# A change to a kernel

A Trainium2 kernel in raw Bass. Each change is traced through the code before it is run; then its result is given, and at the end why.

## The inputs

From the reference program:

~~~python
D_MODEL = 1024
BATCH = 1
SEQ = 256
DEPTH = 2
A_HEADS = 8
A_HEAD_DIM = 64
A_LATENT = 128
IDX_HEADS = 8
IDX_DIM = 32
TOPK_MAX = 256
Q_BLOCK = 128
R_HEADS = 4
R_DK = 128
R_DV = 128
R_CHUNK = 128
CONV_WIDTH = 31
P_HEADS = 8
P_NKEYS = 128
P_EXPERTS = P_NKEYS * P_NKEYS
P_QDIM = 256
P_TOPK = 16
P_TOKEN_BLOCK = 128
EPS = 1e-6
IN_SIZES = (A_HEADS * A_HEAD_DIM,
            A_LATENT,
            IDX_HEADS * IDX_DIM,
            IDX_DIM,
            IDX_HEADS,
            R_HEADS * R_DK,
            R_HEADS * R_DK,
            R_HEADS * R_DV,
            R_HEADS * R_DV)
W_IN_COLS = sum(IN_SIZES)
MIX_WIDTH = A_HEADS * A_HEAD_DIM + R_HEADS * R_DV
kernel_name = 'hybrid_dsa_retention_conformer_peer'
_drawn_inputs = setup_inputs
def setup_inputs(seed: int = 0) -> dict:
    key = jax.random.key(seed)
    ks = iter(jax.random.split(key, 32))
    n_even = (DEPTH + 1) // 2
    n_odd = DEPTH // 2
    D = D_MODEL
    def nrm(shape, scale):
        return jax.random.normal(next(ks), shape, jnp.float32) * scale
    def gain(shape):
        return 1.0 + nrm(shape, 0.01)
    return {
        'x': nrm((BATCH, SEQ, D), 1.0),
        'mix_norm_e': gain((n_even, D)),
        'w_in': nrm((n_even, D, W_IN_COLS), D ** -0.5),
        'kv_norm': gain((n_even, A_LATENT)),
        'w_uk': nrm((n_even, A_HEADS, A_LATENT, A_HEAD_DIM), A_HEAD_DIM ** -0.5),
        'w_uv': nrm((n_even, A_HEADS, A_LATENT, A_HEAD_DIM), A_LATENT ** -0.5),
        'w_o': nrm((n_even, MIX_WIDTH, D), MIX_WIDTH ** -0.5),
        'mix_norm_o': gain((n_odd, D)),
        'conv_w1': nrm((n_odd, D, 2 * D), D ** -0.5),
        'conv_b1': nrm((n_odd, 2 * D), 0.01),
        'conv_dw': nrm((n_odd, CONV_WIDTH, D), CONV_WIDTH ** -0.5),
        'conv_dw_b': nrm((n_odd, D), 0.01),
        'conv_ln_g': gain((n_odd, D)),
        'conv_ln_b': nrm((n_odd, D), 0.01),
        'conv_w2': nrm((n_odd, D, D), D ** -0.5),
        'conv_b2': nrm((n_odd, D), 0.01),
        'ffn_norm': gain((DEPTH, D)),
        'peer_wq': nrm((DEPTH, D, P_HEADS * P_QDIM), D ** -0.5),
        'peer_keys': nrm((DEPTH, 2, P_NKEYS, P_QDIM // 2), (P_QDIM // 2) ** -0.5),
        'peer_u': nrm((DEPTH, P_EXPERTS, D), D ** -0.5),
        'peer_v': nrm((DEPTH, P_EXPERTS, D), D ** -0.5),
        'final_norm': gain((D,)),
    }
def setup_inputs(seed=0):
    import zlib
    import numpy as np
    out = dict(_drawn_inputs(seed))
    spreads = {}
    factors = {'kv_norm': 8.0,
     'mix_norm_o': 8.0,
     'conv_b1': 8.0,
     'conv_dw_b': 5.412,
     'conv_ln_g': 8.0,
     'conv_ln_b': 8.0,
     'conv_b2': 7.175,
     'ffn_norm': 8.0,
     'peer_wq': 3.087,
     'peer_keys': 3.084,
     'peer_u': 3.387,
     'peer_v': 3.053,
     'final_norm': 5.512}
    for name, (base, spread) in spreads.items():
        noise = np.random.default_rng([zlib.crc32(name.encode()), seed]).standard_normal(out[name].shape)
        drawn = base * np.exp(spread * noise) if base else spread * noise
        out[name] = __import__('jax').numpy.asarray(drawn.astype(out[name].dtype))
    for name, factor in factors.items():
        out[name] = (out[name] * factor).astype(out[name].dtype)
    return out
~~~

## The kernel

This version passes the check below. Parts that the changes do not touch are left out, as marked.

~~~python
import concourse.bass as bass
from concourse import mybir
from contextlib import ExitStack
import numpy as np
P = 128
D = 1024
KD = D // P
TILES = 2
SEQ = TILES * P
LAYERS = 2
A_HEADS, A_DIM, LATENT = 8, 64, 128
I_HEADS, I_DIM = 8, 32
TOPK = SEQ // 4
R_HEADS, R_D = 4, 128
TAPS = 31
HIST = TAPS - 1
P_HEADS, P_TOP = 8, 16
PICKS = P_HEADS * P_TOP
# ... lines 19 to 30 left out
RING = 16
# ... lines 32 to 38 left out
TAKEN = -(2.0 ** 127)
OFF = -1e30
LOWEST = -3e38
NORMS = [(0, 0), (0, 1), (1, 0), (1, 1), (2, 0), (3, 0), (2, 1), (3, 1), (4, 0), (4, 1)]
FIN = 8
GAIN_LOADS = [("norm", 0), ("norm", 2), ("norm", 4), ("bias", 0), ("norm", 5), ("norm", 6), ("bias", 1), ("norm", 7), ("norm", 8)]
# ... lines 45 to 54 stand in the diff
            order += [("q", 2, 6), ("q", 2, 7)]
        order += [("w1", p - 1, c) for c in range(2, KD)] + [("w2", p - 1, c) for c in range(4)]
# ... lines 57 to 62 stand in the diff
CONV_TAPS = [(1, 6), (1, 9), (1, 12), (1, 15), (2, 2), (2, 5), (2, 7), (2, 10),
             (2, 12), (2, 15), (3, 1), (3, 4), (3, 6), (3, 9), (3, 11), (3, 14)]
CP_DW, CP_BA, CP_BG, CP_DWB, CP_G, CP_B = 0, KD * TAPS, KD * TAPS + KD, KD * TAPS + 2 * KD, KD * TAPS + 3 * KD, KD * TAPS + 4 * KD
CP = CP_B + KD
def hybrid_decoder_trunk_kernel(nc, x, gains, w_in, kv_norm, uk_t, uv_w, w_o, rot, decay,
                                w1, chan, w2, b2, wq, keys_t, experts0, experts1, out):
    f32, u32 = mybir.dt.float32, mybir.dt.uint32
    ALU, ACT, AX = mybir.AluOpType, mybir.ActivationFunctionType, mybir.AxisListType
    ds = bass.ds
    wq_l = [wq[i, :, :, :] for i in range(LAYERS)]
    table = [experts0, experts1]
    ctx = ExitStack()
    with ctx:
        def sb(name, shape, dt=f32):
            return ctx.enter_context(nc.sbuf_tensor(name, shape, dt))
        def sem(name):
            return ctx.enter_context(nc.semaphore(name))
        ring = sb("ring", [P, RING, 2 * D])
        x_tok = sb("x_tok", [P, TILES, D])
        h_tok = sb("h_tok", [P, TILES, D])
        h_t = sb("h_t", [P, KD, P])
# ... lines 84 to 88 left out
        hc_t = sb("hc_t", [P, KD, P])
        z_t = hc_t
# ... lines 91 to 97 left out
        keys_sb = sb("keys_sb", [P, LAYERS, 2, P])
# ... lines 99 to 106 left out
        e12 = sb("e12", [P, 2, 2, P_TOP])
# ... lines 108 to 110 left out
        gates = sb("gates", [P, TILES, PICKS])
        eidx = sb("eidx", [P, TILES, PICKS], u32)
        idx_now = sb("idx_now", [P, 2, RING], u32)
        hb = sb("hb", [P, RING])
        ge = sb("ge", [P, RING])
        act_v = sb("act_v", [P, RING])
# ... lines 117 to 135 left out
        rel = [in_ring(I_HEADS * P * (t + 1)) for t in range(TILES)]
# ... lines 137 to 148 left out
        in_use = {(w_end - n * part) // (2 * D): job for n, job in ((4, ("rq", 1)), (2, ("rv", 1)), (1, ("rg", 1)), (0, None))}
# ... lines 150 to 156 left out
        rv = in_ring(TILES, R_HEADS * R_D)
        rg = in_ring(TILES, R_HEADS * R_D)
        uvw_sb = in_ring(A_HEADS * A_DIM)
        c_tok = in_ring(TILES, LATENT)
        c_t = in_ring(SEQ)
        wi = in_ring(TILES, I_HEADS)
# ... lines 163 to 165 left out
        score = in_ring(TILES, SEQ)
        decay_sb.append(ring_flat[:, dead_at:dead_at + R_HEADS * 2 * P].rearrange("p (h c) -> p h c", h=R_HEADS))
        assert at[0] <= RING * 2 * D, at[0]
        h_in = [conv_buf[:, t * D:(t + 1) * D].rearrange("p (k c) -> p k c", k=KD) for t in range(TILES)]
        mix_t = [h_in[0], h_in[0]]
        ki_w = h_t
# ... lines 172 to 175 left out
        ckv_raw = in_diag[:, 3 * SEQ:3 * SEQ + TILES * LATENT].rearrange("p (t c) -> p t c", t=TILES)
        mask = gate_sig[:, :, :].rearrange("p k c -> p (k c)").rearrange("p (t c) -> p t c", t=TILES)
# ... lines 178 to 188 left out
        side = ctx.enter_context(nc.psum_tensor("side", [P, 4, 512], f32))
        side_flat = side[:, :, :].rearrange("p b c -> p (b c)")
        ps_s = side[:, 0:2, :]
        ps_q = side[:, 0:2, 2 * P:4 * P]
        pm = ctx.enter_context(nc.psum_tensor("pm", [P, 4 * 512], f32))
        acc = [[side[:, 2, :], side[:, 3, :]], [pm[:, 1024:1536], pm[:, 1536:2048]]]
        x_loaded = [sem(f"x_loaded{t}") for t in range(TILES)]
        w_in_loaded = [sem(f"w_in_loaded{i}") for i in range(len(W_PARTS))]
        rot_loaded, uk_loaded, small_loaded, decay_loaded = sem("rot_loaded"), sem("uk_loaded"), sem("small_loaded"), sem("decay_loaded")
        const_ready = sem("const_ready")
        gain_loaded = [sem(f"gain_loaded{i}") for i in range(2)]
        norm_root, h_ready, h_t_ps, h_t_ready = sem("norm_root"), sem("h_ready"), sem("h_t_ps"), sem("h_t_ready")
        x_ready = sem("x_ready")
        bias_added = sem("bias_added")
        proj_ps = sem("proj_ps")
        proj_read = [sem(f"proj_read{b}") for b in range(4)]
        ckv_root, c_ready = sem("ckv_root"), sem("c_ready")
        idx_ps, rel_ready, score_ready, causal_ready = sem("idx_ps"), sem("rel_ready"), sem("score_ready"), sem("causal_ready")
        taken_ready, mask_ready = sem("taken_ready"), sem("mask_ready")
        rot_ready = sem("rot_ready")
        ki_copied = sem("ki_copied")
        rg_sig = sem("rg_sig")
        ret_s_ps, ret_s_ready, ret_ps = sem("ret_s_ps"), sem("ret_s_ready"), sem("ret_ps")
        gn_var, gn_rooted, b_ready, b_t_ps, b_t_ready = sem("gn_var"), sem("gn_rooted"), sem("b_ready"), sem("b_t_ps"), sem("b_t_ready")
        ql_ps, ql_ready = sem("ql_ps"), sem("ql_ready")
        logit_ps, logit_ready, expo_ready, prob_ready = sem("logit_ps"), sem("logit_ready"), sem("attn_exp"), sem("prob_ready")
        p_t_ps, p_t_ready, o_ps, o_ready, a_ps, a_ready = (sem(n) for n in ("p_t_ps", "p_t_ready", "o_ps", "o_ready", "a_ps", "a_ready"))
# ... lines 216 to 224 stand in the diff
            sem(n) for n in ("conv_steps", "mu_ps", "yc_ready", "ysq_ready", "var_ps", "root_ready", "u_ready", "zsig_ready", "z_ready"))
        w2_ps = sem("w2_ps")
        stored = sem("stored")
        block = ctx.enter_context(nc.Block())
        retention_ps = [side[:, 0:2, :], pm[:, 512:1536].rearrange("p (b c) -> p b c", b=2)]
        retained_ps = [side_flat[:, 1024:1536], pm[:, 1536:2048]]
# ... lines 231 to 247 left out
        def _(sp):
            for t in range(TILES):
# ... lines 250 to 262 left out
            def load_gain(kind, e):
                g = GAIN_LOADS.index((kind, e))
                if g >= 2:
                    user, of = GAIN_LOADS[g - 2]
                    of = max([of] + [n for n, first in SAME_GAIN.items() if user == "norm" and first == of])
                    sp.wait_ge(h_ready if user == "norm" else bias_added, of + 1)
                row = gains[NORMS[e][0]:NORMS[e][0] + 1, :] if kind == "norm" else b2
                sp.dma_start(gain[:, g % 2, :], row.broadcast_to([P, D])).then_inc(gain_loaded[g % 2], 16)
# ... lines 271 to 277 stand in the diff
            def load_chunks(kind, p, first, end):
                view = {"o": w_o, "q": wq_l[p // 2], "w1": w1, "w2": w2}[kind]
                for c in range(first, end):
                    n = CHUNKS.index((kind, p, c))
                    if n >= WBUF:
                        sp.wait_ge(*multiplied(n - WBUF))
                    else:
                        sp.wait_ge(ret_s_ready, 1)
                    sp.dma_start(wbuf[:, n % WBUF, :, :].rearrange("p k c -> p (k c)"), view[:, c, :]) \
                      .then_inc(w_loaded[n % WBUF], 16)
            load_gain("norm", 2)
            load_chunks("o", 0, 0, 2)
            sp.wait_ge(ql_ps, 2)
            sp.wait_ge(taken_ready, 2)
# ... lines 292 to 303 stand in the diff
            load_chunks("w2", 0, 0, 4)
            load_chunks("q", 2, 0, 2)
            load_gain("norm", 6)
            load_chunks("q", 2, 2, 6)
            load_gain("bias", 1)
            load_chunks("w1", 1, 0, 2)
            load_chunks("q", 2, 6, 8)
            load_chunks("w1", 1, 2, KD)
            load_gain("norm", 7)
            load_chunks("w2", 1, 0, 4)
            load_chunks("q", 3, 0, 2)
            load_gain("norm", 8)
            load_chunks("q", 3, 2, 8)
            for t in range(TILES):
                sp.wait_ge(h_ready, FIN + t + 1)
                sp.dma_start(out[t * P:(t + 1) * P, :], h_tok[:, t, :]).then_inc(stored, 16)
            sp.wait_ge(stored, 16 * TILES)
        @block.gpsimd
        def _(pool):
# ... lines 323 to 331 left out
            pool.tensor_tensor(ident2[:, :], ident[:, 0:HALF], ident[:, HALF:P], ALU.add).then_inc(const_ready, 1)
# ... lines 333 to 335 left out
                last = pool.tensor_copy(ki_w[:, k, :].rearrange("p (g c) -> p g c", g=4),
                                        w_part[0][:, k, c0:c0 + I_DIM].unsqueeze(1).broadcast_to([P, 4, I_DIM]))
            last.then_inc(ki_copied, 1)
            for t in range(TILES):
                s = P * (t + 1)
                for src, ready, fill, done in ((score, score_ready, MASKED, causal_ready), (mask, taken_ready, OFF, mask_ready)):
                    pool.wait_ge(ready, t + 1)
                    pool.affine_select(out=src[:, t, 0:s], in_=src[:, t, 0:s], compare_op=ALU.is_ge, fill=fill,
                                       base=P * t, pattern=[[-1, s]], channel_multiplier=1).then_inc(done, 1)
# ... lines 345 to 354 stand in the diff
                            .then_inc(idx_copied, 1)
                        pool.wait_ge(idx_copied, i * 2 + (r0 + 1))
                        for r in range(RING):
                            freed = r0 * RING + r + 1
                            pool.wait_ge(v_multiplied, i * (2 * RING) + freed)
                            if p == 0 and half == 0 and r in in_use:
                                if in_use[r]:
                                    pool.wait_ge(proj_ps, job_of(*in_use[r]) + 1)
                                else:
                                    pool.wait_ge(b_t_ready, 2)
                            if r >= AHEAD:
                                pool.wait_ge(gathered[r - AHEAD], i * 32 + 16 * (r0 + 1))
                            elif p or half:
                                pool.wait_ge(gathered[r - AHEAD + RING], i * 32 + 16 * r0)
                            pool.sem_inc(may_gather, 1)
                            pool.indirect_dma_start(ring[:, r, :], None, table[layer],
                                                    bass.IndirectOffsetOnAxis(idx_now[:, half, r:r + 1], 0)) \
                                .then_inc(gathered[r], 16)
            pool.wait_ge(a_ready, 2)
            for p in range(2 * LAYERS):
                gathers(p)
        @block.scalar
        def _(act):
            def norm(e):
                t = NORMS[e][1]
                if e < 2:
                    act.wait_ge(x_loaded[t], 16)
                else:
                    act.wait_ge(x_ready, X_OF_NORM[e])
# ... lines 384 to 386 left out
            def keep_h_t(e, dst):
                act.wait_ge(h_t_ps, e + 1)
                act.copy(dst, norm_at(e).rearrange("p (k c) -> p k c", k=KD)).then_inc(h_t_ready, 1)
# ... lines 390 to 392 left out
            keep_h_t(0, h_in[0])
            keep_h_t(1, h_in[1])
# ... lines 395 to 463 left out
            keep_probs(0)
            keep_latent_sums(0)
            root_of_group_norm(0)
            keep_qa(1)
            keep_attended(0)
# ... lines 469 to 485 stand in the diff
                for b in range(RING // BATCH):
                    n0 = p * PICKS + b * BATCH
                    c = slice(b * BATCH, (b + 1) * BATCH)
                    act.wait_ge(dots_ready, i * RING + (n0 + BATCH))
                    act.activation(ge[:, c], hb[:, c], ACT.Gelu)
                    act.drain()
                    for j in range(BATCH):
                        r = b * BATCH + j
                        last = act.activation(act_v[:, r:r + 1], ge[:, r:r + 1], ACT.Copy,
                                              scale=gates[:, t, ds(i * RING + r, 1)])
                    last.then_inc(act_ready, BATCH)
                    act.drain()
                    act.wait_ge(v_multiplied, i * RING + (RING + n0 - BATCH))
# ... lines 499 to 520 left out
            def conv_beside(t, i, b):
                if (i, b) in CONV_GATES:
                    gate_of_glu(t, CONV_GATES.index((i, b)))
                elif (i, b) == (4, 0):
                    conv_square(t)
                elif (i, b) == (4, 1):
                    conv_root(t)
                elif (i, b) == (4, 2):
                    conv_swish(t)
                elif (i, b) == (5, 1):
                    norm(2 * t + 5)
# ... lines 532 to 553 stand in the diff
                    if i >= 6 and b == 0:
                        keep_queries(p + 1, i - 6)
                    if i >= 6 and b == 3:
                        gate_exps(p + 1, i - 6)
                if p > 1:
                    if (i, b) == (0, 0):
                        keep_queries(p, 2)
                    if (i, b) == (0, 3):
                        gate_exps(p, 2)
                    if (i, b) == (1, 1):
                        keep_queries(p, 3)
                    if (i, b) == ((4, 3) if p == 2 else (2, 1)):
                        gate_exps(p, 3)
# ... lines 567 to 574 left out
            keep_query(0, 0, 0)
            keep_probs(1)
            gate_exps(0, 0, (0,))
            keep_latent_sums(1)
            keep_query(0, 0, 1)
            keep_attended(1)
            gate_exps(0, 0, (1,))
# ... lines 582 to 585 left out
            for i in range(8):
                expert_round(0, i, lambda b: first_beside(i, b))
                if i == 0:
                    gate_exps(0, 1)
# ... lines 590 to 596 left out
        def _(dve):
            def norm(e):
# ... lines 599 to 602 left out
                g = GAIN_LOADS.index(("norm", SAME_GAIN.get(e, e)))
                dve.wait_ge(gain_loaded[g % 2], 16 * (g // 2 + 1))
                dve.scalar_tensor_tensor(out=h_tok[:, t, :], in0=x_tok[:, t, :], scalar=rstd[:, e:e + 1],
                                         in1=gain[:, g % 2, :], op0=ALU.mult, op1=ALU.mult).then_inc(h_ready, 1)
            dve.sem_inc(s_read, 2)
# ... lines 608 to 611 left out
            for t in range(TILES):
# ... lines 613 to 615 left out
                dve.scalar_tensor_tensor(out=c_tok[:, t, :], in0=ckv_raw[:, t, :], scalar=c_rstd[:, t:t + 1],
                                         in1=kvg, op0=ALU.mult, op1=ALU.mult).then_inc(c_ready, 1)
            def rotary(t, j):
# ... lines 619 to 624 left out
                for a in range(2):
                    dve.tensor_tensor(rot_cos[:, a, :, :], ps[:, :, a, :], cos, ALU.mult)
                    last = dve.tensor_tensor(rot_sin[:, a, :, :], ps[:, :, 1 - a, :], sin, ALU.mult)
# ... lines 628 to 630 left out
                dve.tensor_tensor(rqk[:, j, :, 1, tok], rot_cos[:, 1, :, :], rot_sin[:, 1, :, :], ALU.add).then_inc(rot_ready, 1)
                dve.drain()
            def swish_of_retention(t):
                n = job_of("rg", t)
                dve.wait_ge(rg_sig, t + 1)
                dve.tensor_tensor(rg[:, t, :], pm[:, (n % 4) * 512:(n % 4) * 512 + 512], rg[:, t, :], ALU.mult) \
                    .then_inc(proj_read[n % 4], 1)
            def index_scores(t):
# ... lines 639 to 641 left out
                dve.tensor_tensor(heads_rel, heads_rel, wi[:, t, :].unsqueeze(2).broadcast_to([P, I_HEADS, s]), ALU.mult)
                dve.drain()
                dve.tensor_reduce(score[:, t, 0:s], rel[t].rearrange("p (h s) -> p s h", h=I_HEADS), AX.X, ALU.add) \
                   .then_inc(score_ready, 1)
            def take_top(t):
# ... lines 647 to 653 left out
                dve.tensor_scalar(mask[:, t, 0:s], score[:, t, 0:s], TAKEN, OFF, ALU.not_equal, ALU.mult).then_inc(taken_ready, 1)
            def decay_scores(t):
# ... lines 656 to 658 left out
                dve.tensor_tensor(s_t[t].rearrange("p (b h) c -> p b h c", b=2),
                                  retention_ps[t][:, :, 0:2 * w].rearrange("p b (h c) -> p b h c", h=2),
                                  decay_sb[t].rearrange("p (b h) c -> p b h c", b=2), ALU.mult).then_inc(ret_s_ready, 1)
            def group_norm(t):
                ps = retained_ps[t]
                of_tile = slice(t * R_HEADS, (t + 1) * R_HEADS)
# ... lines 665 to 672 left out
                dve.reciprocal(gn_rstd[:, of_tile], gn_root[:, of_tile])
                dve.drain()
                for h in range(R_HEADS):
                    g = t * R_HEADS + h
                    dve.tensor_scalar(b_tok[t][:, h * R_D:(h + 1) * R_D], ps[:, h * R_D:(h + 1) * R_D],
                                      gn_mv[:, g, 0:1], gn_rstd[:, g:g + 1], ALU.subtract, ALU.mult)
            def gate_retained(t):
                dve.drain()
                dve.tensor_tensor(b_tok[t], b_tok[t], rg[:, t, :], ALU.mult).then_inc(b_ready, 1)
            def logits(t):
# ... lines 683 to 686 left out
                dve.scalar_tensor_tensor(out=lg, in0=logits_at[t].rearrange("p (h s) -> p h s", h=A_HEADS),
                                         scalar=A_DIM ** -0.5, in1=mask[:, t, 0:s].unsqueeze(1).broadcast_to([P, A_HEADS, s]),
                                         op0=ALU.mult, op1=ALU.add)
# ... lines 690 to 693 left out
            def probs(t):
# ... lines 695 to 697 left out
                dve.tensor_reduce(row_sum, lg, AX.X, ALU.add)
# ... lines 699 to 701 left out
                dve.tensor_tensor(lg, lg, row_inv.unsqueeze(2).broadcast_to([P, A_HEADS, s]), ALU.mult).then_inc(prob_ready, 1)
                dve.drain()
            def add_projected(t, c):
                dve.wait_ge(wo_ps, 4 * t + c + 1)
                xs = x_tok[:, t, c * WCOLS:(c + 1) * WCOLS]
                dve.tensor_tensor(xs, xs, wo_at[t][c], ALU.add).then_inc(projected_added, 1)
# ... lines 708 to 726 left out
            def heads_step(p, i, n, pair=(0, 1)):
                t = p % 2
                both = [(b, j) for b in pair for j in range(2)]
                side = {(b, j): ps_s[:, b, j * P:(j + 1) * P] for b, j in both}
                flat = {b: cand[:, b, :, :].rearrange("p a b -> p (a b)") for b in pair}
                if n == 0:
                    read_scores(p, i, pair, both, side)
                elif n == 1:
                    make_candidates(pair, both)
                elif n == 2:
                    take_best(pair, flat)
                elif n == 3:
                    match_picks(pair)
                else:
                    put_picks(p, t, i, pair)
            def heads(p, i, pair=(0, 1)):
                for n in range(5):
# ... lines 744 to 750 stand in the diff
                dve.drain()
                for b, j in both:
                    dve.max_index(top_i[:, b, j, 0:8], top_v[:, b, j, 0:8], side[b, j])
                    last = dve.match_replace(rest[:, b, j, :], top_v[:, b, j, 0:8], side[b, j], LOWEST)
                    if j:
                        last.then_inc(s_read, 1)
                dve.drain()
            def make_candidates(pair, both):
# ... lines 759 to 761 left out
                for b in pair:
                    dve.tensor_tensor(cand[:, b, :, :], top_v[:, b, 0, :].unsqueeze(2).broadcast_to([P, P_TOP, P_TOP]),
                                      top_v[:, b, 1, :].unsqueeze(1).broadcast_to([P, P_TOP, P_TOP]), ALU.add)
# ... lines 765 to 767 left out
            def take_best(pair, flat):
# ... lines 769 to 780 left out
                for b in pair:
                    dve.tensor_scalar(lead[:, b, :], best_v[:, b, :], best_v[:, b, 0:1], None, ALU.subtract).then_inc(lead_ready, 1)
# ... lines 783 to 785 left out
            def match_picks(pair):
# ... lines 787 to 791 left out
                    dve.tensor_tensor(onehot[:, b, :, :, :], best_ab[:, b, :, :].unsqueeze(3).broadcast_to([P, 2, P_TOP, P_TOP]),
                                      iota16[:, :].unsqueeze(1).unsqueeze(1).broadcast_to([P, 2, P_TOP, P_TOP]), ALU.is_equal)
                dve.drain()
                for b in pair:
                    dve.tensor_tensor(onehot[:, b, :, :, :], onehot[:, b, :, :, :],
                                      top_i[:, b, :, :].unsqueeze(2).broadcast_to([P, 2, P_TOP, P_TOP]), ALU.mult)
# ... lines 798 to 804 stand in the diff
                    dve.tensor_reduce(e12[:, b, :, :], onehot[:, b, :, :, :], AX.X, ALU.add)
                    dve.tensor_scalar(gates[:, t, ds(i * (2 * P_TOP) + b * P_TOP, P_TOP)], expo[:, b, :],
                                      expo_sum[:, b:b + 1], None, ALU.mult)
# ... lines 808 to 814 stand in the diff
                rounds = PICKS // RING
                for r in range(RING):
                    if between:
                        between(r)
                    dve.wait_ge(gathered[r], i * 16 + 16 * (p * rounds + 1))
                    dve.scalar_tensor_tensor(out=ring[:, r, 0:D], in0=ring[:, r, 0:D], scalar=1.0, in1=h_tok[:, t, :],
                                             op0=ALU.mult, op1=ALU.mult, accum_out=hb[:, r:r + 1]).then_inc(dots_ready, 1)
            def close_sum(p):
                t = p % 2
                dve.wait_ge(v_multiplied, RING + (p + 1) * PICKS)
                for i in range(2):
                    rows = slice(i * HALF, (i + 1) * HALF)
                    for c in range(2):
                        xs = x_tok[rows, t, c * COLS:(c + 1) * COLS]
                        dve.tensor_tensor(xs, xs, acc[i][c][rows, :], ALU.add)
                dve.drain()
                for i in range(2):
                    rows, others = slice(i * HALF, (i + 1) * HALF), slice((1 - i) * HALF, (2 - i) * HALF)
                    for c in range(2):
                        xs = x_tok[rows, t, c * COLS:(c + 1) * COLS]
                        last = dve.tensor_tensor(xs, xs, acc[i][c][others, :], ALU.add)
# ... lines 836 to 843 left out
            def conv_glu(t, c):
                dve.wait_ge(sig_ready, t * KD + c + 1)
                dve.scalar_tensor_tensor(out=glu[:, c, HIST:HIST + P], in0=pm[:, c % 2 * 512:c % 2 * 512 + P],
                                         scalar=chan_sb[:, CP_BA + c:CP_BA + c + 1], in1=gate_sig[:, c % 4, :],
                                         op0=ALU.add, op1=ALU.mult).then_inc(glu_ready, 1)
            def conv_taps(t, q, s):
                for w in range(s * 8, min(s * 8 + 8, TAPS)):
                    for c in range(2 * q, 2 * q + 2):
                        src, dst = glu[:, c, w:w + P], y_t[:, c, :]
                        tap = chan_sb[:, CP_DW + c * TAPS + w:CP_DW + c * TAPS + w + 1]
                        if w == 0:
                            dve.wait_ge(glu_ready, 2 + t * KD + c + 1)
                            step = dve.tensor_scalar(dst, src, tap, chan_sb[:, CP_DWB + c:CP_DWB + c + 1], ALU.mult, ALU.add)
                        else:
                            dve.wait_ge(conv_steps, (4 * t + q) * 2 * TAPS + 2 * (w - 1) + c % 2 + 1)
                            step = dve.scalar_tensor_tensor(out=dst, in0=src, scalar=tap, in1=dst, op0=ALU.mult, op1=ALU.add)
# ... lines 860 to 864 left out
            def conv_norm(t):
# ... lines 866 to 868 left out
                dve.tensor_tensor(y_t[:, :, :], y_t[:, :, :], rstd_y[:, :].unsqueeze(1).broadcast_to([P, KD, P]), ALU.mult)
                dve.drain()
                for c in range(KD):
                    last = dve.tensor_scalar(y_t[:, c, :], y_t[:, c, :], chan_sb[:, CP_G + c:CP_G + c + 1],
                                             chan_sb[:, CP_B + c:CP_B + c + 1], ALU.mult, ALU.add)
                last.then_inc(u_ready, 1)
            def conv_gate(t):
                dve.wait_ge(zsig_ready, t + 1)
                dve.tensor_tensor(z_t[:, :, :], z_t[:, :, :], y_t[:, :, :], ALU.mult).then_inc(z_ready, 1)
            def conv_out(t):
                g = GAIN_LOADS.index(("bias", t))
                dve.wait_ge(gain_loaded[g % 2], 16 * (g // 2 + 1))
                dve.tensor_tensor(x_tok[:, t, :], x_tok[:, t, :], gain[:, g % 2, :], ALU.add).then_inc(bias_added, 1)
                dve.drain()
                for c in range(4):
                    dve.wait_ge(w2_ps, 4 * t + c // 2 * 2 + 2)
                    xs = x_tok[:, t, c * WCOLS:(c + 1) * WCOLS]
                    dve.tensor_tensor(xs, xs, pm[:, c * WCOLS:(c + 1) * WCOLS], ALU.add)
# ... lines 887 to 891 left out
            heads(0, 0, (0,))
            heads(0, 0, (1,))
            rotary(1, 0)
            decay_scores(1)
            group_norm(1)
# ... lines 897 to 919 stand in the diff
                if (i, r) in CONV_GLUS:
                    conv_glu(t, CONV_GLUS.index((i, r)))
                if (i, r) in CONV_TAPS:
                    n = CONV_TAPS.index((i, r))
                    conv_taps(t, n // 4, n % 4)
# ... lines 925 to 928 left out
                if (i, r) == (4, 14):
                    conv_gate(t)
                if (i, r) == (5, 6):
                    conv_out(t)
                if (i, r) == (5, 10):
# ... lines 934 to 940 stand in the diff
                    norm(2 * p + 2)
                if p > 1:
                    if i == 0 and r in (9, 11, 13, 15):
                        heads_step(p, 2, (r - 9) // 2)
                    if (i, r) == (1, 2):
                        heads_step(p, 2, 4)
                    at = ((4, 6), (4, 8), (4, 12), (4, 15), (5, 3)) if p == 2 else ((2, 1), (2, 3), (2, 5), (2, 7), (2, 12))
                    if (i, r) in at:
                        heads_step(p, 3, at.index((i, r)))
                if p < 3:
                    conv_beside(p - 1, i, r)
                    if i >= 6 and r in (9, 11, 13, 15):
                        heads_step(p + 1, i - 6, (r - 9) // 2)
                    if (i, r) == (7, 2):
                        heads_step(p + 1, 0, 4)
# ... lines 956 to 967 left out
        def _(pe):
# ... lines 969 to 974 left out
            def product(dst, lhs, rhs):
                for k in range(KD):
                    last = pe.matmul(dst, lhs(k), rhs(k), start=(k == 0), stop=(k == KD - 1))
                return last
            pe.sem_inc(v_multiplied, RING)
# ... lines 980 to 983 left out
            def project(kind, t, before_last=None):
# ... lines 985 to 990 left out
                if kind == "ckv":
                    product(ps[:, 0:LATENT], lambda k: h[:, k, :], lambda k: w[:, k, 0:LATENT])
                    c0 = C_WI - C_CKV
                    last = product(ps[:, LATENT:LATENT + I_HEADS], lambda k: h[:, k, :], lambda k: w[:, k, c0:c0 + I_HEADS])
                elif kind == "qi":
                    c0 = C_QI - C_CKV
                    for i in range(2):
                        last = product(ps[:, i * P:(i + 1) * P], lambda k: w[:, k, c0 + i * P:c0 + (i + 1) * P], lambda k: h[:, k, :])
                elif kind == "ki":
                    pe.wait_ge(ki_copied, 1)
                    last = product(ps[:, 0:P], lambda k: ki_w[:, k, :], lambda k: h[:, k, :])
                elif kind == "qa":
                    for i in range(4):
                        last = product(ps[:, i * P:(i + 1) * P], lambda k: w[:, k, i * P:(i + 1) * P], lambda k: h[:, k, :])
                elif kind in ("rq", "rk"):
                    for i in range(2):
                        for a in range(2):
# ... lines 1008 to 1010 left out
                            last = product(ps[:, (2 * i + a) * P:(2 * i + a + 1) * P], lambda k: w[:, k, c0:c0 + 2 * R_D - 1:2],
                                           lambda k: h[:, k, :])
                else:
                    last = product(ps[:, :], lambda k: h[:, k, :], lambda k: w[:, k, :])
                last.then_inc(proj_ps, 1)
            def transpose_latents():
                n = job_of("c_t", 0)
                pe.wait_ge(proj_read[n % 4], n // 4)
                pe.wait_ge(c_ready, TILES)
                for t in range(TILES):
# ... lines 1021 to 1097 left out
            def latent_sums(t):
                pe.wait_ge(p_t_ready, t + 1)
                for half in range(2):
                    for k in range(t + 1):
                        last = pe.matmul(o_at[t][:, half * 512:(half + 1) * 512], c_tok[:, k, :], p_t[t][:, k, half * 512:(half + 1) * 512],
# ... lines 1103 to 1110 left out
            def chunk(kind, p, c):
                n = CHUNKS.index((kind, p, c))
                pe.wait_ge(w_loaded[n % WBUF], 16 * (n // WBUF + 1))
                return wbuf[:, n % WBUF, :, :]
            def output_product(t, c):
                pe.wait_ge(a_ready, t + 1)
                pe.wait_ge(b_t_ready, t + 1)
                if t and c >= 2:
                    pe.wait_ge(projected_added, 4 + c - 1)
                w = chunk("o", t, c)
                product(wo_at[t][c], lambda k: mix_t[t][:, k, :], lambda k: w[:, k, :]).then_inc(wo_ps, 1)
# ... lines 1122 to 1142 left out
            output_product(0, 0)
            output_product(0, 1)
            logit_products(1)
            for c in range(2, 4):
                output_product(0, c)
            pe.wait_ge(logit_ready, 2)
            project("rk", 1, lambda: norm_h_t(2))
            def await_h_t(e):
                pe.wait_ge(h_t_ready, e + 1)
            def heads_start(p):
                await_h_t((2, 3, 5, 7)[p])
# ... lines 1154 to 1168 stand in the diff
            def both_queries(p, i):
                for b in range(2):
                    queries(p, i, b)
            def both_scores(p, i):
                for b in range(2):
                    scores(p, i, b)
            def expert_round(p, i, between=None):
                if p and i == 0:
                    pe.wait_ge(x_ready, (0, 3, 5, 7)[p])
                for r0 in range(0, RING, 2):
                    n = p * PICKS + i * RING + r0
                    pe.wait_ge(diag_ready, n + 2)
                    for c in range(2):
                        for r in (r0, r0 + 1):
                            for half in range(2):
                                rows = slice(half * HALF, (half + 1) * HALF)
                                j = (half + r) % 2
                                step = pe.matmul(acc[half][c][j * HALF:(j + 1) * HALF, :], diag[rows, r % (2 * BATCH), :],
                                                 ring[rows, r, D + c * COLS:D + (c + 1) * COLS],
                                                 start=(i == 0 and r0 == 0), stop=(i == 7 and r0 == RING - 2))
                            if c:
                                step.then_inc(v_multiplied, 1)
                    if between and (r0 + 2) % BATCH == 0:
                        between(r0 // BATCH)
            def conv_in(t, c):
                w = chunk("w1", t, c)
                pe.wait_ge(glu_ready, t * KD + c + 1)
                for j in range(2):
                    last = product(pm[:, c % 2 * 512 + j * P:c % 2 * 512 + (j + 1) * P],
                                   lambda k: w[:, k, j * P:(j + 1) * P], lambda k: hc_t[:, k, :])
                last.then_inc(pw_ps, 1)
            def conv_mean(t):
                pe.wait_ge(conv_steps, (t + 1) * KD * TAPS)
                product(pm[:, 0:P], lambda k: mean_w[:, :], lambda k: y_t[:, k, :]).then_inc(mu_ps, 1)
            def conv_variance(t):
                pe.wait_ge(ysq_ready, t + 1)
                product(pm[:, P:2 * P], lambda k: mean_w[:, :], lambda k: z_t[:, k, :]).then_inc(var_ps, 1)
            def conv_out(t, c):
                pe.wait_ge(z_ready, t + 1)
                w = chunk("w2", t, c)
                dst = pm[:, c * WCOLS:(c + 1) * WCOLS]
                product(dst, lambda k: z_t[:, k, :], lambda k: w[:, k, :]).then_inc(w2_ps, 1)
            def conv_beside(t, i, b):
# ... lines 1212 to 1214 left out
                if (i, b) in CONV_INS:
                    conv_in(t, CONV_INS.index((i, b)))
# ... lines 1217 to 1226 left out
            queries(0, 0, 0)
            scores(0, 0, 0)
            transpose_probs(1)
            latent_sums(1)
            queries(0, 0, 1)
            attended_values(1)
            scores(0, 0, 1)
            pe.wait_ge(a_ready, 2)
            project("rq", 1)
            project("rv", 1)
            retention_scores(1)
            retain(1)
# ... lines 1239 to 1261 stand in the diff
                        both_scores(p, 2)
                    if (i, b) == (1, 0):
                        both_queries(p, 3)
                    if (i, b) == (1, 2):
                        both_scores(p, 3)
                if p < 3:
# ... lines 1268 to 1270 left out
                    if i >= 5 and b == 3:
                        both_queries(p + 1, i - 5)
                    if i >= 6 and b == 1:
                        both_scores(p + 1, i - 6)
# ... lines 1275 to 1289 left out
def kernel(**inputs):
# ... lines 1291 to 1299 left out
    for n, (first, end) in enumerate(sorted(W_PARTS)):
        parts[n] = w_in[:, :, first:end].reshape(P, KD * (end - first))
# ... lines 1302 to 1329 left out
~~~

## The check

Each version is built for the chip and then run in the instruction-level simulator with its race detector on. The run must end, and the outputs must be finite and agree with the reference within bounds. A version can fail by a data race, a semaphore race, a deadlock, NaN or inf, wrong values, a read of memory that it has not written, or a refusal by the build. The simulator fills memory that was never written with NaN and refuses most reads of bytes that still belong to an earlier tile. The race detector takes semaphore waits and drains, with what follows from them, as order. Queue order serves between TensorE's matmuls and transposes, except in the row-tile case below; on another engine it does not order a compute instruction's write after an earlier compute instruction's read, whatever the distance. It also counts as data races, when nothing orders them, two engines on one PSUM bank and 32-partition quadrant, reads included; two matmuls from different row tiles of one tiling mode into one bank and quadrant; and two Pool instructions in which different Q7 cores both read or both write the same 16 partitions, the cores being counted from each operand's start partition. A wait on an engine's compute instruction covers its earlier compute instructions. Most reads of SBUF or PSUM bytes last written under another tensor's name are refused, padding included.

## Change 1, to the kernel above

~~~diff
--- before.py
+++ after.py
@@ -45,10 +45,8 @@
 SAME_GAIN = {1: 0, 3: 2, 9: 8}
 X_OF_NORM = [0, 0, 1, 2, 3, 4, 5, 6, 7, 8]
 def weight_chunks():
-    order = [("o", 0, c) for c in range(4)] + [("q", 0, h) for h in range(2)]
-    for k in range(2):
-        order += [("q", 0, 2 * k + 2), ("q", 0, 2 * k + 3), ("o", 1, 2 * k), ("o", 1, 2 * k + 1)]
-    order += [("q", 0, 6), ("q", 0, 7)] + [("q", 1, h) for h in range(P_HEADS)]
+    order = [("o", 0, c) for c in range(4)] + [("q", 0, h) for h in range(4)]
+    order += [("o", 1, c) for c in range(4)] + [("q", 0, h) for h in range(4, 8)] + [("q", 1, h) for h in range(4)]
     for p in (1, 2):
         order += [("w1", p - 1, c) for c in range(2)]
         if p == 2:
@@ -57,6 +55,9 @@
         order += [("q", p + 1, h) for h in range(6)]
     return order + [("q", 3, 6), ("q", 3, 7)]
 CHUNKS = weight_chunks()
+SELECTIONS = [(0, 0), (0, 1), (0, 2), (1, 2), (0, 3), (1, 3), (1, 0), (1, 1)] + [(p, i) for p in (2, 3) for i in range(4)]
+def nth_head(p, i, b):
+    return 2 * SELECTIONS.index((p, i)) + b + 1
 CONV_INS = [(0, 2), (0, 3), (1, 1), (1, 2), (1, 3), (2, 0), (2, 1), (2, 2)]
 CONV_GATES = [(0, 3), (1, 0), (1, 2), (1, 3), (2, 0), (2, 1), (2, 2), (2, 3)]
 CONV_GLUS = [(1, 1), (1, 5), (1, 13), (2, 1), (2, 5), (2, 9), (2, 13), (3, 1)]
@@ -216,9 +217,10 @@
         wo_ps, projected_added = sem("wo_ps"), sem("projected_added")
         w_loaded = [sem(f"w_loaded{i}") for i in range(WBUF)]
         q_ps, q_t_ready, s_ps, s_read, topk_on = sem("q_ps"), sem("q_t_ready"), sem("s_ps"), sem("s_read"), sem("topk_on")
-        lead_ready, gate_exp, picks_ready = sem("lead_ready"), sem("gate_exp"), sem("picks_ready")
+        lead_ready, gate_exp = sem("lead_ready"), sem("gate_exp")
         gathered = [sem(f"gathered{r}") for r in range(RING)]
         idx_copied, may_gather = sem("idx_copied"), sem("may_gather")
+        picks_ready = [sem(f"picks_ready{t}") for t in range(TILES)]
         dots_ready, act_ready, diag_ready, v_multiplied = (sem(n) for n in ("dots_ready", "act_ready", "diag_ready", "v_multiplied"))
         pw_ps, sig_ready, glu_ready = sem("pw_ps"), sem("sig_ready"), sem("glu_ready")
         conv_steps, mu_ps, yc_ready, ysq_ready, var_ps, root_ready, u_ready, zsig_ready, z_ready = (
@@ -271,7 +273,7 @@
             def multiplied(n):
                 kind, p, c = CHUNKS[n]
                 if kind == "q":
-                    return q_ps, p * P_HEADS + c + 1
+                    return q_ps, nth_head(1 if (p, c) >= (0, 4) and p == 0 else p, c // 2, c % 2)
                 if kind == "w1":
                     return pw_ps, p * KD + c + 1
                 return (wo_ps if kind == "o" else w2_ps), p * 4 + c + 1
@@ -292,12 +294,10 @@
             sp.dma_start(decay_sb[1], decay).then_inc(decay_loaded, 16)
             load_chunks("o", 0, 2, 4)
             load_chunks("q", 0, 0, 4)
-            load_chunks("o", 1, 0, 2)
-            load_chunks("q", 0, 4, 6)
-            load_chunks("o", 1, 2, 4)
-            load_chunks("q", 0, 6, 8)
+            load_chunks("o", 1, 0, 4)
+            load_chunks("q", 0, 4, 8)
             load_gain("norm", 4)
-            load_chunks("q", 1, 0, 8)
+            load_chunks("q", 1, 0, 4)
             load_gain("bias", 0)
             load_chunks("w1", 0, 0, KD)
             load_gain("norm", 5)
@@ -345,10 +345,13 @@
             def gathers(p):
                 layer, t = p // 2, p % 2
                 rounds = PICKS // RING
+                if p == 1:
+                    pool.wait_ge(picks_ready[t], P_HEADS)
                 with pool.Fori(0, rounds // 2) as i:
                     for half in range(2):
                         r0 = p * rounds + half
-                        pool.wait_ge(picks_ready, i * 2 + (r0 + 1))
+                        if p != 1:
+                            pool.wait_ge(picks_ready[t], i * 2 + (layer * rounds + half + 1))
                         pool.wait_ge(v_multiplied, i * (2 * RING) + (r0 * RING + 1))
                         pool.sem_inc(may_gather, 1)
                         pool.tensor_copy(idx_now[:, half, :], eidx[:, t, ds(i * (2 * RING) + half * RING, RING)]) \
@@ -469,17 +472,16 @@
             keep_retained(0)
             keep_absorbed(1)
             def keep_input(e):
-                keep_h_t(e, hc_t[:, :, :] if e in (4, 6) else h_t[:, :, :])
+                keep_h_t(e, hc_t[:, :, :] if e in (3, 4, 6) else h_t[:, :, :])
             def keep_query(p, i, b):
-                u = p * P_HEADS + b
-                act.wait_ge(q_ps, i * 2 + (u + 1))
+                act.wait_ge(q_ps, nth_head(p, i, b))
                 act.copy(q_t[:, b, :], ps_q[:, b, :]).then_inc(q_t_ready, 1)
             def keep_queries(p, i):
                 for b in range(2):
                     keep_query(p, i, b)
             def gate_exps(p, i, pair=(0, 1)):
                 for b in pair:
-                    act.wait_ge(lead_ready, i * 2 + (p * P_HEADS + b + 1))
+                    act.wait_ge(lead_ready, nth_head(p, i, b))
                     act.activation(expo[:, b, :], lead[:, b, :], ACT.Exp, accum_out=expo_sum[:, b:b + 1]).then_inc(gate_exp, 1)
             def expert_round(p, i, between=None):
                 t = p % 2
@@ -532,22 +534,16 @@
                 elif (i, b) == (5, 2):
                     keep_input(2 * t + 5)
             def first_beside(i, b):
-                if i < 2 and b in (1, 2):
-                    keep_query(0, i + 1, b - 1)
-                if (i, b) == (2, 0):
+                if i == 0 and b in (1, 2):
+                    keep_query(0, 1, b - 1)
+                if (i, b) == (1, 2):
                     norm(3)
-                if (i, b) == (2, 2):
-                    gate_exps(0, 2)
-                if (i, b) == (2, 3):
-                    keep_queries(0, 3)
-                if (i, b) == (3, 0):
+                if (i, b) == (1, 3):
                     keep_input(3)
-                if (i, b) == (3, 2):
-                    gate_exps(0, 3)
-                if i >= 4 and b == 0:
-                    keep_queries(1, i - 4)
-                if i >= 4 and b == 3:
-                    gate_exps(1, i - 4)
+                if i >= 2 and b == 0:
+                    keep_queries(*SELECTIONS[i])
+                if i >= 2 and b == 3:
+                    gate_exps(*SELECTIONS[i])
             def beside(p, i, b):
                 if p < 3:
                     conv_beside(p - 1, i, b)
@@ -744,7 +740,7 @@
                     heads_step(p, i, n, pair)
             def read_scores(p, i, pair, both, side):
                 for b in pair:
-                    dve.wait_ge(s_ps, i * 2 + (p * P_HEADS + b + 1))
+                    dve.wait_ge(s_ps, nth_head(p, i, b))
                     dve.sem_inc(topk_on, 1)
                     for j in range(2):
                         dve.max(top_v[:, b, j, 0:8], side[b, j])
@@ -798,7 +794,7 @@
                 dve.drain()
             def put_picks(p, t, i, pair):
                 for b in pair:
-                    dve.wait_ge(gate_exp, i * 2 + (p * P_HEADS + b + 1))
+                    dve.wait_ge(gate_exp, nth_head(p, i, b))
                     dve.reciprocal(expo_sum[:, b:b + 1], expo_sum[:, b:b + 1])
                 dve.drain()
                 for b in pair:
@@ -808,7 +804,7 @@
                 dve.drain()
                 for b in pair:
                     dve.scalar_tensor_tensor(out=eidx[:, t, ds(i * (2 * P_TOP) + b * P_TOP, P_TOP)], in0=e12[:, b, 0, :],
-                                             scalar=float(P), in1=e12[:, b, 1, :], op0=ALU.mult, op1=ALU.add).then_inc(picks_ready, 1)
+                                             scalar=float(P), in1=e12[:, b, 1, :], op0=ALU.mult, op1=ALU.add).then_inc(picks_ready[t], 1)
                 dve.drain()
             def expert_round(p, i, between=None):
                 t = p % 2
@@ -897,23 +893,15 @@
             swish_of_retention(1)
             gate_retained(1)
             def first_beside(i, r):
-                if (i, r) == (2, 3):
+                if (i, r) == (1, 9):
                     for c in range(2, 4):
                         add_projected(1, c)
-                if i == 2 and r in (4, 6, 8, 10):
-                    heads_step(0, 2, (r - 4) // 2)
-                if (i, r) == (2, 7):
+                if (i, r) == (1, 14):
                     norm(3)
-                if (i, r) == (2, 14):
-                    heads_step(0, 2, 4)
-                if i == 3 and r in (6, 8, 10, 12):
-                    heads_step(0, 3, (r - 6) // 2)
-                if (i, r) == (3, 15):
-                    heads_step(0, 3, 4)
-                if i >= 4 and r in (9, 11, 13, 15):
-                    heads_step(1, i - 4, (r - 9) // 2)
-                if i >= 5 and r == 2:
-                    heads_step(1, i - 5, 4)
+                if i >= 2 and r in (9, 11, 13, 15):
+                    heads_step(*SELECTIONS[i], (r - 9) // 2)
+                if i >= 3 and r == 2:
+                    heads_step(*SELECTIONS[i - 1], 4)
             def conv_beside(t, i, r):
                 if (i, r) == (0, 8):
                     glu_history(t)
@@ -934,7 +922,7 @@
                     norm(2 * t + 5)
             def beside(p, i, r):
                 if (i, r) == (0, 2):
-                    heads_step(p, 3 if p == 1 else 1, 4)
+                    heads_step(p, 1, 4)
                 if (i, r) == (0, 3):
                     close_sum(p - 1)
                 if (i, r) == (0, 7):
@@ -1154,15 +1142,14 @@
                 if p == 0:
                     pe.wait_ge(small_loaded, 32)
             def queries(p, i, b):
-                u = p * P_HEADS + 2 * i + b
-                w = chunk("q", p, 2 * i + b)
-                pe.wait_ge(s_read, u + 1)
+                w = chunk("q", 0 if p == 1 and i >= 2 else p, 2 * i + b)
+                pe.wait_ge(s_read, nth_head(p, i, b))
+                of_tile = hc_t if p == 1 else h_t
                 for j in range(2):
-                    last = product(ps_q[:, b, j * P:(j + 1) * P], lambda k: w[:, k, j * P:(j + 1) * P], lambda k: h_t[:, k, :])
+                    last = product(ps_q[:, b, j * P:(j + 1) * P], lambda k: w[:, k, j * P:(j + 1) * P], lambda k: of_tile[:, k, :])
                 last.then_inc(q_ps, 1)
             def scores(p, i, b):
-                u = p * P_HEADS + b
-                pe.wait_ge(q_t_ready, i * 2 + (u + 1))
+                pe.wait_ge(q_t_ready, nth_head(p, i, b))
                 for j in range(2):
                     last = pe.matmul(ps_s[:, b, j * P:(j + 1) * P], q_t[:, b, j * P:(j + 1) * P], keys_sb[:, p // 2, j, :], start=True, stop=True)
                 last.then_inc(s_ps, 1)
@@ -1239,23 +1226,21 @@
             project("rg", 1)
             transpose_retained(1)
             def first_beside(i, b):
-                if i < 2:
-                    if b < 2:
-                        queries(0, i + 1, b)
-                    else:
-                        scores(0, i + 1, b - 2)
-                        output_product(1, 2 * i + b - 2)
-                if (i, b) == (2, 2):
-                    both_queries(0, 3)
-                if (i, b) == (3, 0):
-                    both_scores(0, 3)
+                if i == 0 and b < 2:
+                    queries(0, 1, b)
+                if i == 0 and b >= 2:
+                    scores(0, 1, b - 2)
+                    output_product(1, b - 2)
+                if i == 1 and b < 2:
+                    output_product(1, b + 2)
+                if (i, b) == (1, 3):
                     norm_h_t(3)
-                if (i, b) == (3, 3):
+                if (i, b) == (2, 3):
                     heads_start(1)
-                if i >= 3 and b == 3 and i < 7:
-                    both_queries(1, i - 3)
-                if i >= 4 and b == 1:
-                    both_scores(1, i - 4)
+                if 1 <= i < 7 and b == 3:
+                    both_queries(*SELECTIONS[i + 1])
+                if i >= 2 and b == 1:
+                    both_scores(*SELECTIONS[i])
             def beside(p, i, b):
                 if p > 1:
                     if (i, b) == (0, 1):
~~~

### Trace

**Step 1. The hunks in order.**
- `weight_chunks`: new `CHUNKS` order; only `("q", 1, 0..3)` remains for p=1.
- New `SELECTIONS` and `nth_head`, a global head number from 1.
- `picks_ready` becomes two semaphores, one per tile.
- `multiplied`: the `q_ps` target goes through `nth_head`; a chunk `("q", 0, c>=4)` is freed by its p=1 use.
- SP loads are reordered.
- Pool `gathers`: p=1 waits once for `picks_ready[1] >= P_HEADS`; other p wait per round.
- ACT: `keep_input(3)` goes to `hc_t`; waits on `q_ps` and `lead_ready` use `nth_head`; `first_beside` is rescheduled.
- DVE: waits on `s_ps` and `gate_exp` use `nth_head`; `put_picks` increments `picks_ready[t]`; `first_beside` is rescheduled; `beside` at (0, 2) runs `heads_step(p, 1, 4)`.
- PE: `queries` reads `hc_t` for p=1 and shares chunks; `scores` is renumbered; `first_beside` is rescheduled.

**Step 2. Do the chunk order, the SP order and the PE order agree?** `CHUNKS` is now o0 0..3 (n=0..3), q0 0..3 (4..7), o1 0..3 (8..11), q0 4..7 (12..15), q1 0..3 (16..19), then w1 from 20. SP issues `load_chunks("o", 1, 0, 4)`, `("q", 0, 4, 8)`, `("q", 1, 0, 4)` in that order. PE uses q0 2,3 in round 0, o1 0,1 in round 0, o1 2,3 in round 1, then at b=3 of rounds 1 to 6 the pairs of (0,2), (1,2), (0,3), (1,3), (1,0), (1,1). That is 12,13 twice, 14,15 twice, 16,17, 18,19. First uses are monotone, and chunk 12 is freed at `nth_head(1,2,0)` = 7, its second use. `WBUF` is in a left-out line, but any value of at least 2 serves this pair reuse. The sharing is sound: `wq_l[p // 2]` is `wq_l[0]` for both p=0 and p=1.

**Step 3. Is the score PSUM protected under the new numbering?** `queries` waits `s_read >= nth_head`, and DVE presets it by 2, so head u needs u-2 heads read. For (1,2,0), u=7: five reads are needed, and the fifth is head (0,2,0), the previous user of bank 0. For (0,1,0), u=3: one read, head (0,0,0). For (1,1,1), u=16: fourteen reads, through (1,0,1). `scores` waits for ACT's copy of the same head through `q_t_ready`. Banks 0 and 1 of `side` therefore pass from reader to writer in order.

**Step 4. Does `hc_t` hold tile 1's input while p=1 queries read it?** ACT writes it in `keep_input(3)` at (1,3), after `h_t_ps >= 4`. PE runs `heads_start(1)`, with `await_h_t(3)`, at (2,3), before the queries of (1,2). Meanwhile `h_t` keeps norm 2's data for (0,2) and (0,3). The next write, `keep_input(4)`, waits `h_t_ps >= 5`, whose PE transposes follow the last p=1 queries at (6,3) in the PE queue. That closes the reuse; aliases of `hc_t` in left-out lines cannot be judged.

**Step 5. Does the earlier residual and norm block itself?** DVE at (1,9) calls `add_projected(1, 2)` and `(1, 3)`, waiting `wo_ps` 7 and 8. PE issues those products at (1,0) and (1,1), after rows 0..7 of round 1, whose dots DVE has finished before r=9. They also need `projected_added` 5 and 6, from calls in left-out lines; the printed lines show no cycle. ACT's `norm(3)` at (1,2) follows the x update, DVE's `norm(3)` is at (1,14), and PE's `norm_h_t(3)` is at (1,3). The order runs forward.

**Step 6. The p=0 selection pipeline.** For i=2: PE queried (0,2) at (1,3), ACT copies at (2,0), PE scores at (2,1), DVE steps 0..3 run at r=9,11,13,15, ACT takes exponentials at (2,3), and DVE step 4 is at (3,2). `picks_ready[0]` becomes 6 there. Round 4 needs 5, round 5 needs 6. (0,3) is `SELECTIONS[4]`, so its step 4 falls at (5,2) and gives 8; round 6 needs 7. Pool's p=0 waits are met in time.

**Step 7. When does tile 1 reach eight picks?** `put_picks` increments `picks_ready[1]` once per b, so twice per pair:
- (1,2), `SELECTIONS[3]`: step 4 at (4,2), count 2.
- (1,3), `SELECTIONS[5]`: step 4 at (6,2), count 4.
- (1,0), `SELECTIONS[6]`: step 4 at (7,2), count 6.
- (1,1), `SELECTIONS[7]`: steps 0..3 at (7,9..15). Step 4 is absent from `first_beside`, because `heads_step(*SELECTIONS[i - 1], 4)` with i=7 reaches only index 6.

Its step 4 is `if (i, r) == (0, 2): heads_step(p, 1, 4)` in `beside`, thus inside expert round 0 of p=1.

**Step 8. Can DVE arrive at that point?** In `expert_round` each r calls `between(r)` and then `dve.wait_ge(gathered[r], i * 16 + 16 * (p * rounds + 1))`. With p=1, i=0, r=0, `between(0)` performs no pick step and the wait is `gathered[0] >= 144`. Eight rounds of p=0 give 128. The missing 16 come from the first indirect DMA of `gathers(1)`. Pool stands before it at `pool.wait_ge(picks_ready[t], P_HEADS)`, that is `picks_ready[1] >= 8`, with the count at 6.

The last two increments lie behind DVE's waits at r=0 and r=1. DVE waits for Pool's gather and Pool waits for DVE's picks. `picks_ready[1]` has only the `put_picks` increment, and its other user, p=3, comes later still. Gathers of p=0 cannot supply 144, since each slot gets 16 per round for eight rounds.

**Step 9. Could the earlier form have hidden this?** The removed wait for the first round of p=1 was `picks_ready >= 9`, with fourteen picks made by that time and the last pair due at r=2. It asked for one head. The new wait asks for the pair not yet stored, so the cycle is new with this diff.

**Step 10. The remaining places.** Pool for p=2 waits `picks_ready[0] >= 9` and upwards; (2,0) gives 9 and 10 at (7,2) of p=1. For p=3 the same holds on index 1. `beside` at (0,2) with `heads_step(p, 1, 4)` matches p=2 and p=3. The gain load `("bias", 0)` needs `h_ready >= 4`, met by `norm(3)` in round 1. These add no fault.

**Step 11. Weighing.** The p=0 reordering traces as ordered. The cycle between `gathered[0] >= 144` on DVE and `picks_ready[1] >= 8` on Pool exists on every schedule and depends on no left-out value. A hidden alias of `hc_t` is only a possibility. The forecast is a deadlock at the start of the second expert pass.

Verdict before the run: it deadlocks (chance of passing: 3 in 100).

### Result

The version deadlocked.

~~~text
DeadlockException: Deadlock detected!
simulate(): machine quiescent with 10 timeline(s) still parked — deadlock:
  Core 0: DVE waits for PL, PL waits for DVE.
  The program has branches, so an instruction said to be still to come may never run.
  Core 0: DVE is stuck at I-4506 (TensorScalarPtr, kernel.py:816): gathered0 (Sem168) is 128 and must be >= 144. PL I-564 (DMACopy, kernel.py:373) would add 16, but comes 10 instructions after I-537, where PL is stuck; 5 more instructions would add to it.
  Core 0: PL is stuck at I-537 (RegisterMove, just after kernel.py:373): picks_ready1 (Sem187) is 6 and must be >= 8. DVE I-4519 (TensorScalarPtr, kernel.py:806) would add 1, but comes 10 instructions after I-4506, where DVE is stuck; 9 more instructions would add to it.
  Core 0: ACT is stuck at I-2006 (Activation, kernel.py:492): dots_ready (Sem188) is 128 and must be >= 132. DVE I-4506 (TensorScalarPtr, kernel.py:816) would add 1, but DVE is stuck at it; 383 more instructions would add to it.
  Core 0: PE is stuck at I-8569 (EventSemaphore, just before kernel.py:1173): x_ready (Sem119) is 2 and must be >= 3. DVE I-4533 (TensorTensor, kernel.py:831) would add 1, but comes 22 instructions af
~~~

## Trying a fix

Step 8 found it: DVE lacks the 16 that take gathered0 from 128 to 144, and PL lacks the two picks that take picks_ready1 from 6 to 8. Pool must wait only for stored heads in round 0, and for all eight before heads 2 and 3 are read.

~~~diff
--- before.py
+++ after.py
@@ -347,5 +347,5 @@
                 rounds = PICKS // RING
                 if p == 1:
-                    pool.wait_ge(picks_ready[t], P_HEADS)
+                    pool.wait_ge(picks_ready[t], P_HEADS - 2)
                 with pool.Fori(0, rounds // 2) as i:
                     for half in range(2):
@@ -353,4 +353,6 @@
                         if p != 1:
                             pool.wait_ge(picks_ready[t], i * 2 + (layer * rounds + half + 1))
+                        elif half:
+                            pool.wait_ge(picks_ready[t], P_HEADS)
                         pool.wait_ge(v_multiplied, i * (2 * RING) + (r0 * RING + 1))
                         pool.sem_inc(may_gather, 1)
~~~

A count of 6 covers heads 4 to 7, 0 and 1, so round 0 may read head 0. Its gathers let DVE pass r=0 and r=1 and store heads 2 and 3, which raises the count to 8 before Pool enters round 1. Later rounds then find all picks stored. The new waits add no cycle in printed lines. The main risk is a race that the deadlock hid, such as an alias of hc_t in a left-out line. Chance of passing: 85 in 100.

The patched version passed the check.

The pass confirms that round 0 can start at a count of 6 and that no hidden fault appears in the simulator; the patched version was not run on a chip. The patch cures the cycle. It asks for more than it must: round 1 reads only head 1, which 6 already covers, yet waits for 8. Moving step 4 of (1,1) to r=0, before the `gathered[0]` wait, would by the printed lines also break the cycle, but it was not tried.

## Why change 1 failed

A wait for a full count is safe only if none of the counted increments lies behind work that the waiting engine has still to issue. The rule comes from the code: `put_picks` is the only source of `picks_ready[t]`, and `beside` runs its last call for pass 1 after DVE's first waits on that pass's gathers. Before the change, Pool asked per round for the picks that the round reads, so the late pair was not needed to start. By the code, a chip would hang too: the cycle lies in the program's own waits (not run).

The trace in hindsight. Step 7 decided it, by finding step 4 of (1,1) left to the next pass, and step 8 closed the cycle. Steps 3 and 9 recount correctly as well. Steps 2, 4, 5 and 6 leaned on left-out lines: `WBUF`, aliases of `hc_t`, the earlier `projected_added` calls, and the early steps of (0,1). The failing run completed the dots of pass 0, so it met no block there; the patched version leaves those parts unchanged, and its pass settles the doubts within the simulator.

To carry over. When per-round waits are merged into one wait for a full count, check that the last increment does not lie behind a consumer wait that the first guarded transfer must satisfy. Where items are made out of index order, find which partial count already covers the first round.
